# A change to a kernel

A Trainium2 kernel in raw Bass. Each change is traced through the code before it is run; then its result is given, and at the end why.

## The inputs

From the reference program:

~~~python
D_MODEL = 1024
BATCH = 1
SEQ = 512
DEPTH = 1
DEC_BATCH = 1
DEC_SEQ = 64
PAST_LEN = 1024
CHUNK = 64
N_META = 16
POOL_W = D_MODEL // 2
POOL_WINDOWS = (2, 4, 8, 16)
N_POOL_GROUPS = len(POOL_WINDOWS)
POOL_GC = POOL_W // N_POOL_GROUPS
POOL_STATE = max(POOL_WINDOWS) - 1
SB_HEADS = 8
SB_HEAD_DIM = 64
ATTN_W = SB_HEADS * SB_HEAD_DIM
QBLOCK = 128
D_FF = 4 * D_MODEL
IN_W = POOL_W + 3 * ATTN_W + 2 * D_MODEL
LN_EPS = 1e-5
ALPHA = (2.0 * DEPTH) ** 0.25
BETA_INIT = (8.0 * DEPTH) ** -0.25
SB_SCALE = SB_HEAD_DIM ** -0.5
kernel_name = "hybrid_pool_stickbreak_streaming_step"
_drawn_inputs = setup_inputs
def setup_inputs(seed: int = 0) -> dict:
    key = jax.random.key(seed)
    ks = jax.random.split(key, 24)
    def nrm(k, shape, scale):
        return jax.random.normal(k, shape, jnp.float32) * scale
    return {
        "x_prompt": nrm(ks[0], (BATCH, SEQ, D_MODEL), 1.0),
        "x_sample": nrm(ks[1], (DEC_BATCH, DEC_SEQ, D_MODEL), 1.0),
        "cache_k": nrm(ks[2], (DEPTH, DEC_BATCH, PAST_LEN, SB_HEADS, SB_HEAD_DIM), 1.0),
        "cache_v": nrm(ks[3], (DEPTH, DEC_BATCH, PAST_LEN, SB_HEADS, SB_HEAD_DIM), 1.0),
        "state_pool": nrm(ks[4], (DEPTH, DEC_BATCH, POOL_STATE, POOL_W), 1.0),
        "meta": nrm(ks[5], (N_META, D_MODEL), 1.0),
        "ln_in_g": 1.0 + nrm(ks[6], (D_MODEL,), 0.05),
        "ln_in_b": nrm(ks[7], (D_MODEL,), 0.02),
        "w_in": nrm(ks[8], (DEPTH, D_MODEL, IN_W), D_MODEL ** -0.5),
        "b_in": nrm(ks[9], (DEPTH, IN_W), 0.02),
        "w_pool_grp": nrm(ks[10], (DEPTH, N_POOL_GROUPS, POOL_GC, POOL_GC), POOL_GC ** -0.5),
        "pool_scale": 1.0 + nrm(ks[11], (DEPTH, POOL_W), 0.1),
        "w_br_pool": nrm(ks[12], (DEPTH, POOL_W, D_MODEL), POOL_W ** -0.5 * BETA_INIT),
        "w_br_attn": nrm(ks[13], (DEPTH, ATTN_W, D_MODEL), ATTN_W ** -0.5 * BETA_INIT),
        "w_out": nrm(ks[14], (DEPTH, D_MODEL, D_MODEL), D_MODEL ** -0.5 * BETA_INIT),
        "b_out": nrm(ks[15], (DEPTH, D_MODEL), 0.02),
        "ln1_g": 1.0 + nrm(ks[16], (DEPTH, D_MODEL), 0.05),
        "ln1_b": nrm(ks[17], (DEPTH, D_MODEL), 0.02),
        "w_mlp1": nrm(ks[18], (DEPTH, D_MODEL, D_FF), D_MODEL ** -0.5 * BETA_INIT),
        "b_mlp1": nrm(ks[19], (DEPTH, D_FF), 0.02),
        "w_mlp2": nrm(ks[20], (DEPTH, D_FF, D_MODEL), D_FF ** -0.5 * BETA_INIT),
        "b_mlp2": nrm(ks[21], (DEPTH, D_MODEL), 0.02),
        "ln2_g": 1.0 + nrm(ks[22], (DEPTH, D_MODEL), 0.05),
        "ln2_b": nrm(ks[23], (DEPTH, D_MODEL), 0.02),
    }
def setup_inputs(seed=0):
    import zlib
    import numpy as np
    out = dict(_drawn_inputs(seed))
    spreads = {}
    factors = {'cache_k': 8.0,
     'cache_v': 3.957,
     'state_pool': 4.142,
     'ln_in_b': 2.737,
     'pool_scale': 3.919,
     'b_out': 3.435,
     'ln1_b': 2.84,
     'b_mlp1': 6.828,
     'b_mlp2': 3.356,
     'ln2_b': 2.912}
    for name, (base, spread) in spreads.items():
        noise = np.random.default_rng([zlib.crc32(name.encode()), seed]).standard_normal(out[name].shape)
        drawn = base * np.exp(spread * noise) if base else spread * noise
        out[name] = __import__('jax').numpy.asarray(drawn.astype(out[name].dtype))
    for name, factor in factors.items():
        out[name] = (out[name] * factor).astype(out[name].dtype)
    return out
~~~

## The kernel

This version passes the check below. Parts that the changes do not touch are left out, as marked.

~~~python
from contextlib import ExitStack
import concourse.bass as bass
from concourse import mybir
F32 = mybir.dt.float32
F32R = mybir.dt.float32r
BF16 = mybir.dt.bfloat16
ALU = mybir.AluOpType
ACT = mybir.ActivationFunctionType
P = 128
D_MODEL, META, SEQ, DEC, PAST = 1024, 16, 512, 64, 1024
HEADS, HD = 8, 64
ATTN_W, POOL_W, D_FF = HEADS * HD, 512, 4096
POOL_WINDOWS = (2, 4, 8, 16)
STATE = max(POOL_WINDOWS) - 1
T = META + SEQ + DEC
TA = SEQ + DEC
HT, HA = T // 2, TA // 2
KC = D_MODEL // P
PAIRS = HEADS // 2
ALPHA = 2.0 ** 0.25
SB_SCALE = HD ** -0.5
LN_EPS = 1e-5
NEG = -1.0e30
BANK = 512
# ... lines 25 to 29 left out
RAW, SPLIT = 4, 2
# ... lines 31 to 36 left out
GROUPS, OPS = 4, 7
# ... lines 38 to 54 left out
V_BIN, V_PSCALE, V_BOUT = 0, 32, 36
V_LNIN_G, V_LNIN_B, V_LN1_G, V_LN1_B, V_LN2_G, V_LN2_B = 44, 52, 60, 68, 76, 84
V_B1, V_B2, V_COUNT = 92, 124, 132
C_U, C_Q, C_K, C_GATE = 0, 4, 8, 16
# ... lines 59 to 93 left out
LAG = 4
# ... lines 95 to 102 left out
def encoder_step(nc, x, wstream, w2_d, vecs_d, bv_d, kc_d, vc_d, state_d, wpool_d, y_out, k_out, v_out, s_out):
    with ExitStack() as ctx:
        base = 16512
        def sb(name, shape, dt, at):
            return nc.alloc_sbuf_tensor_at(name, [P] + shape, dt, offset=base + 4 * at)
        def sem(name):
            return ctx.enter_context(nc.semaphore(name))
# ... lines 110 to 126 left out
        wpool = sb("wpool", [4, P], F32, 19232)
        A0 = 19744
        kcache = sb("kcache", [PAIRS, PAST], F32, A0)
        vcache = sb("vcache", [8, ATTN_W], F32, A0 + 4096)
# ... lines 131 to 143 left out
        inv_d = sb("inv_d", [P], F32, A0 + 32832)
# ... lines 145 to 163 left out
        stay_hi = [sb(f"stay_hi{i}", [2, UNIT], F32R, A0 + at) for i, at in enumerate((4608, 9216, 18432))]
        stay_lo = [sb(f"stay_lo{i}", [2, UNIT], F32R, A0 + at + 2 * UNIT) for i, at in enumerate((4608, 9216, 18432))]
        r1 = sb("r1", [KC, TA], F32, A0)
        sum1, sumsq1, var1, rstd1, mean1 = (
            sb(name, [TA], F32, A0 + 27968 + i * TA)
            for i, name in enumerate(("sum1", "sumsq1", "var1", "rstd1", "mean1")))
# ... lines 170 to 175 left out
        sum2, sumsq2, var2, rstd2, mean2 = (
            sb(name, [TA], F32, A0 + 23040 + i * TA)
            for i, name in enumerate(("sum2", "sumsq2", "var2", "rstd2", "mean2")))
        sq2 = sb("sq2", [2, TA], F32, A0 + 23040 + 5 * TA)
        first_r2 = sb("first_r2", [TA], F32R, A0 + 23040 + 7 * TA)
        k2_hi = sb("k2_hi", [UNIT], F32R, A0 + 16192)
        k2_lo = sb("k2_lo", [UNIT], F32R, A0 + 17216)
# ... lines 183 to 193 stand in the diff
        lin = ctx.enter_context(nc.psum_tensor("lin", [P, 2, BANK], F32))
        small = ctx.enter_context(nc.psum_tensor("small", [P, BANK], F32))
        zf = z[:, :, :].rearrange("p b n -> p (b n)")
        vecs_in, bv_in, wpool_in = sem("vecs_in"), sem("bv_in"), sem("wpool_in")
        kc_in, vc_in, state_in = sem("kc_in"), sem("vc_in"), sem("state_in")
        x_in = [[sem(f"x_in{h}_{k}") for k in range(KC // 2)] for h in range(2)]
        unit_in = [sem(f"unit_in{s}") for s in range(RAW)]
        hi_split, lo_split = sem("hi_split"), sem("lo_split")
        half_done, unit_done = sem("half_done"), sem("unit_done")
        bank_free = [sem("bank_free0"), sem("bank_free1")]
        made, consts = sem("made"), sem("consts")
        q_zero, bq8_done = sem("q_zero"), sem("bq8_done")
        v_ready, k_stored, v_stored, s_stored, y_stored = (
            sem("v_ready"), sem("k_stored"), sem("v_stored"), sem("s_stored"), sem("y_stored"))
        qk_done, abs_done, expn_done, ln_done, sp_done = (
            sem("qk_done"), sem("abs_done"), sem("expn_done"), sem("ln_done"), sem("sp_done"))
        sphi_done, splo_done, run_done, tri_done, w_done, pv_done = (
            sem("sphi_done"), sem("splo_done"), sem("run_done"), sem("tri_done"), sem("w_done"), sem("pv_done"))
        attn_hi_done, attn_lo_done = sem("attn_hi_done"), sem("attn_lo_done")
        win_done, ust_done, pooled = sem("win_done"), sem("ust_done"), sem("pooled")
        pool_mm, pool_scaled, pool_hi_done, pool_lo_done = (
# ... lines 215 to 224 stand in the diff
            sem("n1_prep1"), sem("n1_prep"), sem("n1_first"), sem("n1_shift"), sem("n1_d0"))
        n1_sq, n1_sum, n1_sumsq, n1_terms = sem("n1_sq"), sem("n1_sum"), sem("n1_sumsq"), sem("n1_terms")
        n1_msq, n1_mean, n1_var, n1_guess, n1_rstd = (
            sem("n1_msq"), sem("n1_mean"), sem("n1_var"), sem("n1_guess"), sem("n1_rstd"))
        n1_centred_v, n1_centred_g, n1_scaled, n1_hi, n1_lo = (
            sem("n1_centred_v"), sem("n1_centred_g"), sem("n1_scaled"), sem("n1_hi"), sem("n1_lo"))
        ones_made = sem("ones_made")
        r2_based, b2_made = sem("r2_based"), sem("b2_made")
        set_in = [[sem(f"set_in{e}_{i}") for i in range(4)] for e in range(2)]
        s_made, s_hi, s_lo, op_done, r_added = (
            sem("s_made"), sem("s_hi"), sem("s_lo"), sem("op_done"), sem("r_added"))
        t_made, ones_2_made = sem("t_made"), sem("ones_2_made")
        n2_first, n2_shift, n2_d0, n2_terms = sem("n2_first"), sem("n2_shift"), sem("n2_d0"), sem("n2_terms")
        n2_sq, n2_sum, n2_sumsq = ([sem(f"{n}{h}") for h in range(2)] for n in ("n2_sq", "n2_sum", "n2_sumsq"))
        n2_msq, n2_mean, n2_var, n2_guess, n2_rstd = (
            sem("n2_msq"), sem("n2_mean"), sem("n2_var"), sem("n2_guess"), sem("n2_rstd"))
        n2_centred_v, n2_centred_g, n2_scaled, n2_out = (
            sem("n2_centred_v"), sem("n2_centred_g"), sem("n2_scaled"), sem("n2_out"))
        f_hi_done, f_sq_done, f_lo_done = sem("f_hi_done"), sem("f_sq_done"), sem("f_lo_done")
        class Norm:
            def __init__(self, name, width, r_at, tmp_at, g, b, col, direct, by_dve, sq_slots=2):
# ... lines 246 to 257 left out
                self.s = {s: sem(f"{name}_{s}") for s in names}
# ... lines 259 to 269 left out
                return z[:, 2, 0:self.hw] if h == 0 else small[:, 0:self.hw]
            def mean_bank(self, h):
                return z[:, h, 0:self.hw]
            def sq_bank(self, h):
                return xo[:, h, 0:self.hw]
# ... lines 275 to 281 stand in the diff
            if m < 2:
                return whi[:, m, :], wlo[:, m, :]
            return (k2_hi[:, :], k2_lo[:, :]) if m == 2 else (k3_hi[:, :], k3_lo[:, :])
        def r0_mean(h):
# ... lines 286 to 295 stand in the diff
        def f_op(o, i, part):
            return f_ops[:, PAIR_AT[i], o, part, :]
        def op_home(o):
            if o % 3 == 0:
                return third_hi[:, :], third_lo[:, :]
# ... lines 301 to 358 left out
        def v_bank(t):
            return xo[:, t, :] if t < 2 else lin[:, t - 2, :] if t < 4 else small[:, :]
        @block.sync
        def _(sp):
            def load_unit(q4, j, first=False):
                if not first:
                    sp.wait_ge(lo_split, (q4 - 1) * RAW + j + 1)
                sp.dma_start(raw[:, j, :], wstream[q4 * RAW + j]).then_inc(unit_in[j], 16)
            for h in range(2):
# ... lines 368 to 382 stand in the diff
            def load_set(s, g, i):
                sp.dma_start(w_set[g % 2][:, i, :], w2_d[s, g, i]).then_inc(set_in[g % 2][i], 16)
            for s in range(2):
                end = U_MLP1[s] + PASS_UNITS[s]
                for i, u in ((AL, end - 4), (DE, end - 3), (BE, end - 2), (GA, end - 2)):
                    sp.wait_ge(lo_split, u + 1)
                    load_set(s, 0, i)
                sp.wait_ge(f_lo_done, F_TILES * (s + 1))
                for i in (BE, AL, DE, GA):
                    load_set(s, 1, i)
                for g in range(2, GROUPS):
                    o = OPS * (GROUPS * s + g - 2)
                    sp.wait_ge(s_made, 4 * (GROUPS * s + g - 2) + 4)
                    load_set(s, g, BE)
                    sp.wait_ge(s_lo, o + 5)
                    load_set(s, g, AL)
                    sp.wait_ge(s_lo, o + 6)
                    load_set(s, g, DE)
                    sp.wait_ge(s_lo, o + 7)
                    load_set(s, g, GA)
                sp.wait_ge(s_lo, OPS * (GROUPS * s + 3))
                for j in range(RAW):
                    load_unit((U_MLP1[s + 1]) // RAW, j, first=True)
                with sp.Fori(U_MLP1[s + 1] // RAW + 1, (U_MLP1[s + 1] + PASS_UNITS[s + 1]) // RAW + 2 * s) as q4:
                    for j in range(RAW):
                        load_unit(q4, j)
            for h in range(2):
                for k in range(KC):
                    sp.wait_ge(n2_out, KC * h + k + 1)
                    sp.dma_start(y_out[:, k, half(h)], r2[:, k, half(h)]).then_inc(y_stored, 16)
            sp.wait_ge(y_stored, 2 * 16 * KC)
            sp.wait_ge(k_stored, 16)
            sp.wait_ge(v_stored, 32)
            sp.wait_ge(s_stored, 16)
        @block.tensor
        def _(pe):
            def split_ready(q4, j):
                pe.wait_ge(lo_split, 4 * q4 + j + 1)
# ... lines 421 to 444 left out
            def linear_pair(u, n, hi, lo, col, hw, chunk_ready=None, between=None):
# ... lines 446 to 448 left out
                for h in range(2):
# ... lines 450 to 456 left out
                    for e, k in steps:
# ... lines 458 to 462 left out
                        if chunk_ready is not None and e == 0:
# ... lines 464 to 467 left out
                        if (h, e, k) == (1, 0, 2) and between is not None:
                            between()
            def norm_shift(ln, h):
                pe.matmul(ln.shift_bank(h), inv_d[:, :], ln.r[:, 0, ln.cols(h)], start=True, stop=True)\
                    .then_inc(ln.s["shift_mm"], 1)
            def norm_sums(ln, h):
                c = ln.cols(h)
                if ln.direct:
                    pe.wait_ge(ln.s["sum"], ln.direct - 1)
                    pe.matmul(ln.mean_bank(h), inv_d[:, :], ln.sum[:, 0, c], start=True, stop=False)
                    pe.wait_ge(ln.s["sumsq"], ln.direct - 1)
                    pe.matmul(ln.sq_bank(h), inv_d[:, :], ln.sumsq[:, 0, c], start=True, stop=False)
                for i, k in enumerate(range(ln.direct, KC)):
                    pe.wait_ge(*ln.d_ready(h, i))
                    pe.matmul(ln.mean_bank(h), inv_d[:, :], ln.r[:, k, c], start=(k == 0), stop=(k == KC - 1))
# ... lines 483 to 511 stand in the diff
                        if k == 0:
                            pe.wait_ge(lo_split, m0 + 1)
                            if 2 * h + m0 // 2:
                                pe.wait_ge(bank_free[0], N_K + 2 * h + m0 // 2)
                        pe.wait_ge(n0_lo, KC * h + k + 1)
                        last = keys_half(m0, h, k)
                        if k == KC - 1:
                            last.then_inc(done, 1)
                    if k >= LAG:
                        if k == LAG:
                            pe.wait_ge(lo_split, m0 + 2)
# ... lines 523 to 532 stand in the diff
            for m in range(4):
                linear(1, m, N_Q + m, h_hi, h_lo, META, HA)
            def values():
                for j in range(4):
                    split_ready(2, j)
# ... lines 538 to 548 left out
            def linear_half(u, h):
                if u < U_GATE:
                    n, col, hw = N_U + u - U_U, 0, HT
# ... lines 552 to 562 left out
            def scores(i):
                if i == 0:
                    pe.wait_ge(kc_in, 16)
                    pe.wait_ge(made, 11)
# ... lines 567 to 628 left out
            def weighted_values(i):
                pe.wait_ge(w_done, 2 * i + 1)
                if i < 3:
                    if i == 0:
                        pe.wait_ge(vc_in, 16)
# ... lines 634 to 821 left out
            def end_half(m, h):
                home = end_home(m)
                bank, before = out_bank(m, h)
                if h == 0:
                    pe.wait_ge(lo_split, U_MLP2 + m + 1)
# ... lines 827 to 853 left out
        def _(act):
            def apart():
                act.wait_ge(consts, 1)
            def split(q4, j):
# ... lines 858 to 860 left out
                nc.scalar.activation(whi[:, j % SPLIT, :], raw[:, j, :], ACT.Copy).then_inc(hi_split, 1)
            def split_kept(u, home, free):
                act.wait_ge(unit_in[u % RAW], 16 * (u // RAW + 1))
                act.wait_ge(unit_done, free)
                nc.scalar.activation(home[0], raw[:, u % RAW, :], ACT.Copy).then_inc(hi_split, 1)
            def split_next(q4, j):
                split(q4 + (j + 1) // 4, (j + 1) % 4)
            def split_end(m):
                u = U_MLP2 + m
                act.wait_ge(unit_in[u % RAW], 16 * (u // RAW + 1))
                act.wait_ge(unit_done, U_MLP2 + (-1, 0, 0, 0, 1, 2, 0, 0)[m])
                nc.scalar.activation(end_home(m)[0], raw[:, u % RAW, :], ACT.Copy).then_inc(hi_split, 1)
# ... lines 873 to 883 left out
            def square_half(ln, k, h):
# ... lines 885 to 887 left out
                nc.scalar.activation(ln.sq[:, k % 2, ln.cols(h)], ln.r[:, k, ln.cols(h)], ACT.Square)\
                    .then_inc(ln.s["half_sq"], 1)
            def mean_out(ln, h):
                act.wait_ge(*ln.count("terms", h, ln.terms))
                nc.scalar.activation(ln.var[:, 0, ln.cols(h)], ln.mean_bank(h), ACT.Square)\
                    .then_inc(ln.s["msq"], 1)
                nc.scalar.activation(ln.mean[:, 0, ln.cols(h)], ln.mean_bank(h), ACT.Copy)\
                    .then_inc(ln.s["mean"], 1)
            def root(ln, h):
# ... lines 897 to 899 left out
                nc.scalar.activation(rstd, ln.var[:, 0, c], ACT.Ln).then_inc(ln.s["guess"], 1)
# ... lines 901 to 903 left out
                nc.scalar.activation(ln.sumsq[:, 0, c], rstd, ACT.Square).then_inc(ln.s["guess"], 1)
            def norm_hi(ln, k, h):
                act.wait_ge(*ln.count("scaled", h, k + 1))
                c = ln.cols(h)
                out = h_hi[:, k, ln.col + c.start:ln.col + c.stop]
# ... lines 909 to 931 stand in the diff
                nc.scalar.activation(guess0[:, c], rstd0[:, c], ACT.Square).then_inc(n0_guess, 1)
            def norm0_hi(k, h):
                act.wait_ge(n0_scaled, KC * h + k + 1)
                nc.scalar.activation(h_hi[:, k, half0(h)], r0[:, k, half0(h)], ACT.Identity, bias=vec(V_LNIN_B + k))\
                    .then_inc(n0_hi, 1)
            def split_keys(m):
                act.wait_ge(unit_in[m], 16)
                nc.scalar.activation(key_home(m)[0], raw[:, m, :], ACT.Copy).then_inc(hi_split, 1)
            def key_out(m, h):
                if h:
                    act.wait_ge(unit_done, U_K + m + 1)
                else:
# ... lines 944 to 977 stand in the diff
            norm0_hi(2, 1)
            norm0_hi(3, 1)
            key_out(3, 0)
            for k in range(4, KC):
                norm0_hi(k, 1)
# ... lines 983 to 985 left out
            nc.scalar.activation(whi[:, 0, :], raw[:, 0, :], ACT.Copy).then_inc(hi_split, 1)
# ... lines 987 to 989 left out
            for m in range(4):
                split_next(1, m)
                act.wait_ge(half_done, N_Q + m + 1)
                nc.scalar.activation(q_t[:, m, 0:HA], lin[:, 0, 0:HA], ACT.Identity, bias=bq8[:, m:m + 1],
                                     scale=SB_SCALE).then_inc(bank_free[0], 1)
            act.wait_ge(made, 7)
            nc.scalar.activation(tri_r[:, :], tri[:, :], ACT.Copy)
            nc.scalar.activation(below_r[:, :], below[:, :], ACT.Copy).then_inc(consts, 1)
# ... lines 998 to 1008 left out
            def logarithm(i, p):
# ... lines 1010 to 1012 left out
                nc.scalar.activation(at, at, ACT.Ln, bias=1.0).then_inc(ln_done, 1)
# ... lines 1014 to 1021 left out
            def pool_output_hi():
                act.wait_ge(pool_scaled, 5)
                act.wait_ge(k_stored, 16)
                nc.scalar.activation(pool_hi[:, :, 0:SEQ], u_t[:, :, META:UP], ACT.Copy).then_inc(pool_hi_done, 1)
                nc.scalar.activation(pool_hi[:, :, SEQ:TA], u_t[:, :, UP + STATE:UT], ACT.Copy)\
                    .then_inc(pool_hi_done, 1)
            def sums_hi(i):
                for p, (a, b) in enumerate(pieces(i)):
# ... lines 1030 to 1038 left out
                    nc.scalar.activation(out, src, ACT.Copy).then_inc(sphi_done, 1)
# ... lines 1040 to 1049 left out
            def head_out_hi(i):
# ... lines 1051 to 1053 left out
                if i == 2:
                    for e in range(2):
                        rows = slice(64 * e, 64 * e + 64)
                        src = small[rows, :].rearrange("p (c n) -> p c n", c=PAIRS)[:, :, 64 * e:64 * e + 64]
                        nc.scalar.activation(attn_hi[rows, :, SEQ:TA], src, ACT.Copy).then_inc(attn_hi_done, 1)
                else:
                    nc.scalar.activation(attn_hi[:, (i - 3) // 2, 0:SEQ], pair_out, ACT.Copy).then_inc(attn_hi_done, 1)
            def after_half(u, h):
                if h:
                    split((u + 2) // 4, (u + 2) % 4)
                elif u < U_GATE:
                    m = u - U_U
                    act.wait_ge(half_done, N_U + m + 1)
                    nc.scalar.activation(u_t[:, m, 0:HT], lin[:, 0, 0:HT], ACT.Identity,
                                         bias=vec(V_BIN + C_U + m)).then_inc(bank_free[0], 1)
                else:
                    m = u - U_GATE
                    act.wait_ge(half_done, N_GATE + m + 1)
                    nc.scalar.activation(gates[:, m // KC, m % KC, 0:HA], lin[:, 0, 0:HA], ACT.Identity,
                                         bias=vec(V_BIN + C_GATE + m)).then_inc(bank_free[0], 1)
# ... lines 1074 to 1114 left out
            def residual_hi(m):
                act.wait_ge(bank_free[0], N_BR + m + 1)
                act.wait_ge(bank_free[1], N_BR + m + 1)
                nc.scalar.activation(r1[:, m, :], h_hi[:, m, META:T].bitcast(F32), ACT.Identity,
                                     bias=vec(V_BOUT + m), scale=ALPHA).then_inc(n1_prep1, 1)
# ... lines 1120 to 1163 left out
            def norm1_hi(k, h):
                act.wait_ge(n1_scaled, KC * h + k + 1)
                nc.scalar.activation(h_hi[:, k, META + h * HA:META + (h + 1) * HA], r1[:, k, half(h)], ACT.Identity,
                                     bias=vec(V_LN1_B + k)).then_inc(n1_hi, 1)
# ... lines 1168 to 1314 left out
            def square2(m, h):
# ... lines 1316 to 1318 left out
                nc.scalar.activation(sq2[:, m % 2, half(h)], r2[:, m, half(h)], ACT.Square).then_inc(n2_sq[h], 1)
            def mean2_out(h):
                act.wait_ge(n2_terms, h + 1)
                nc.scalar.activation(var2[:, half(h)], r2_mean(h), ACT.Square).then_inc(n2_msq, 1)
                nc.scalar.activation(mean2[:, half(h)], r2_mean(h), ACT.Copy).then_inc(n2_mean, 1)
            def root2(h):
                c = half(h)
                act.wait_ge(n2_var, 2 * h + 2)
                nc.scalar.activation(rstd2[:, c], var2[:, c], ACT.Ln).then_inc(n2_guess, 1)
# ... lines 1328 to 1330 left out
                nc.scalar.activation(sumsq2[:, c], rstd2[:, c], ACT.Square).then_inc(n2_guess, 1)
# ... lines 1332 to 1364 left out
        def _(dve):
            tt = nc.vector.tensor_tensor
            stt = nc.vector.scalar_tensor_tensor
            def split(q4, j):
                dve.wait_ge(hi_split, 4 * q4 + j + 1)
                tt(wlo[:, j % SPLIT, :], raw[:, j, :], whi[:, j % SPLIT, :].bitcast(F32), ALU.subtract)\
                    .then_inc(lo_split, 1)
            def split_next(q4, j):
                split(q4 + (j + 1) // 4, (j + 1) % 4)
            def split_end(m):
                u, home = U_MLP2 + m, end_home(m)
                dve.wait_ge(hi_split, u + 1)
                tt(home[1], raw[:, u % RAW, :], home[0].bitcast(F32), ALU.subtract).then_inc(lo_split, 1)
            def split_kept(u, home):
                dve.wait_ge(hi_split, u + 1)
                tt(home[1], raw[:, u % RAW, :], home[0].bitcast(F32), ALU.subtract).then_inc(lo_split, 1)
            def norm_shift(ln, h):
                dve.wait_ge(ln.s["shift_mm"], h + 1)
                nc.vector.tensor_scalar(ln.shift[:, 0, ln.cols(h)], ln.shift_bank(h), D_MODEL / P, None,
                                        ALU.mult).then_inc(ln.s["shift"], 1)
# ... lines 1385 to 1403 left out
            def inverse(ln, h):
                c = ln.cols(h)
                dve.wait_ge(*ln.count("guess", h, 3))
                stt(out=ln.sumsq[:, 0, c], in0=ln.var[:, 0, c], scalar=-0.5, in1=ln.sumsq[:, 0, c],
                    op0=ALU.mult, op1=ALU.mult).then_inc(ln.s["rstd"], 1)
                dve.wait_ge(*ln.count("rstd", h, 1))
                stt(out=ln.rstd[:, 0, c], in0=ln.sumsq[:, 0, c], scalar=1.5, in1=ln.rstd[:, 0, c],
                    op0=ALU.add, op1=ALU.mult).then_inc(ln.s["rstd"], 1)
                dve.wait_ge(*ln.count("rstd", h, 2))
            def norm_scale(ln, k, h):
# ... lines 1414 to 1418 left out
                stt(out=ln.r[:, k, c], in0=ln.r[:, k, c], scalar=vec(ln.g + k), in1=ln.rstd[:, 0, c],
                    op0=ALU.mult, op1=ALU.mult).then_inc(ln.s["scaled"], 1)
            def norm_lo(ln, k, h):
# ... lines 1422 to 1424 left out
                stt(out=h_lo[:, k, cc], in0=ln.r[:, k, c], scalar=vec(ln.b + k), in1=h_hi[:, k, cc].bitcast(F32),
                    op0=ALU.add, op1=ALU.subtract).then_inc(ln.s["lo"], 1)
            def scale_half(ln, h, between=None):
                for k in range(KC):
                    norm_scale(ln, k, h)
                    if k:
                        norm_lo(ln, k - 1, h)
# ... lines 1432 to 1472 stand in the diff
                stt(out=h_lo[:, k, half0(h)], in0=r0[:, k, half0(h)], scalar=vec(V_LNIN_B + k),
                    in1=h_hi[:, k, half0(h)].bitcast(F32), op0=ALU.add, op1=ALU.subtract).then_inc(n0_lo, 1)
            def split_keys(m):
                home = key_home(m)
# ... lines 1477 to 1512 stand in the diff
                scale0(k, 1)
                norm0_lo(k - 1, 1)
            norm0_lo(7, 1)
            nc.vector.tensor_scalar(bq8[:, :], vecs[:, V_BIN + C_Q:V_BIN + C_Q + 4], SB_SCALE, None, ALU.mult)\
                .then_inc(bq8_done, 1)
            def add_bias(out, src, col, freed=None):
                op = nc.vector.tensor_scalar(out, src, vec(col), None, ALU.add)
                if freed is not None:
# ... lines 1521 to 1523 left out
            for m in range(4):
                split_next(1, m)
                dve.wait_ge(unit_done, U_Q + m + 1)
                nc.vector.tensor_scalar(q_t[:, m, HA:SEQ], lin[:, 1, 0:SEQ - HA], vec(V_BIN + C_Q + m), SB_SCALE,
                                        ALU.add, ALU.mult)
                for e in range(2):
                    rows = slice(64 * e, 64 * e + 64)
                    last = nc.vector.tensor_scalar(q_s[rows, 2 * m + e, :], lin[rows, 1, SEQ - HA:HA],
                                                   vecs[rows, V_BIN + C_Q + m:V_BIN + C_Q + m + 1], SB_SCALE,
                                                   ALU.add, ALU.mult)
                last.then_inc(bank_free[1], 1)
            def softplus(i):
                n = pieces_before(i)
                def add(out, term, first):
# ... lines 1538 to 1543 left out
                    tt(out, out, term, ALU.add).then_inc(run_done, 1)
# ... lines 1545 to 1610 left out
            def values_out():
                dve.wait_ge(unit_done, U_V + 4)
                dve.wait_ge(bv_in, 16)
                for t in (2, 3, 4, 0, 1):
                    tt(v_t[:, t, :], v_bank(t), bv[:, :], ALU.add).then_inc(v_ready, 1)
# ... lines 1616 to 1821 left out
            def weight_sum(s, g, n):
                w, done = w_set[g % 2], GROUPS * s + g
# ... lines 1824 to 1897 left out
            def add_half(m, h):
                bank, _ = out_bank(m, h)
# ... lines 1900 to 1903 left out
                tt(r2[:, m, half(h)], lin[:, bank, 0:HA], r2[:, m, half(h)], ALU.add).then_inc(bank_free[bank], 1)
            def first_shifted2(h):
                dve.wait_ge(n2_shift, h + 1)
                tt(r2[:, 0, half(h)], r2_shift(h), r2[:, 0, half(h)], ALU.add).then_inc(n2_d0, 1)
            def variance2(h):
# ... lines 1909 to 1913 left out
                nc.vector.tensor_scalar(var2[:, c], var2[:, c], LN_EPS, None, ALU.max).then_inc(n2_var, 1)
            def centre2(h):
                dve.wait_ge(n2_mean, h + 1)
                for k in range(BY_DVE2[h]):
                    tt(r2[:, k, half(h)], r2[:, k, half(h)], r2_mean(h), ALU.subtract).then_inc(n2_centred_v, 1)
# ... lines 1919 to 1927 left out
            def scale2(k, h):
# ... lines 1929 to 1932 left out
                stt(out=r2[:, k, half(h)], in0=r2[:, k, half(h)], scalar=vec(V_LN2_G + k), in1=r2_shift(h),
                    op0=ALU.mult, op1=ALU.mult).then_inc(n2_scaled, 1)
# ... lines 1935 to 1962 left out
            variance2(1)
            centre2(1)
            inverse2(1)
            for k in range(KC):
                scale2(k, 1)
# ... lines 1968 to 1974 stand in the diff
                for k in range(max(first, ln.by_dve[h]), stop):
                    nc.gpsimd.tensor_tensor(ln.r[:, k, c], ln.r[:, k, c], ln.mean[:, 0, c], ALU.subtract)\
                        .then_inc(ln.s["centred_g"], 1)
            def lo_part(u):
# ... lines 1979 to 2002 stand in the diff
            pool.wait_ge(made, 5)
            nc.gpsimd.affine_select(out=tri[:, :], in_=tri[:, :], compare_op=ALU.is_ge, fill=0.0, base=0,
                                    pattern=[[-1, P]], channel_multiplier=1).then_inc(made, 1)
            nc.gpsimd.affine_select(out=below[:, :], in_=below[:, :], compare_op=ALU.is_ge, fill=0.0, base=-1,
                                    pattern=[[1, P]], channel_multiplier=-1).then_inc(made, 1)
            nc.gpsimd.affine_select(out=ident[:, :], in_=ident[:, :], compare_op=ALU.not_equal, fill=1.0, base=0,
# ... lines 2009 to 2014 stand in the diff
                                    base=-1, pattern=[[1, P]], channel_multiplier=-1).then_inc(made, 1)
            lead = UP - META - TAIL
            nc.gpsimd.affine_select(out=mask_tail[:, :], in_=mask_tail[:, :], compare_op=ALU.is_ge, fill=NEG,
                                    base=-lead, pattern=[[0, META]], channel_multiplier=1)
            nc.gpsimd.affine_select(out=mask_new[:, :, :], in_=mask_new[:, :, :], compare_op=ALU.is_ge, fill=NEG,
# ... lines 2020 to 2022 left out
            nc.gpsimd.affine_select(out=mask_tail[:, :], in_=mask_tail[:, :], compare_op=ALU.is_ge, fill=NEG,
                                    base=lead - 1, pattern=[[1, META]], channel_multiplier=-1).then_inc(made, 1)
            nc.gpsimd.affine_select(out=mask_new[:, :, :], in_=mask_new[:, :, :], compare_op=ALU.is_ge, fill=NEG,
                                    base=P - DEC - 1, pattern=[[0, HEADS], [1, DEC]], channel_multiplier=-1)\
                .then_inc(made, 1)
# ... lines 2028 to 2036 left out
            pool.dma_start(v_out[4 * P:T, :], v_t[4 * P - TAIL:P, 4, :]).then_inc(v_stored, 16)
# ... lines 2038 to 2042 left out
            done = 2
            for g, w in enumerate(POOL_WINDOWS):
                src, reach = u_t[:, g, :], 1
                while reach < w:
# ... lines 2047 to 2050 left out
                    pool.wait_ge(win_done, done)
# ... lines 2052 to 2055 left out
                pool.wait_ge(win_done, done)
# ... lines 2057 to 2060 left out
                if g < 3:
                    last.then_inc(win_done, 1)
                    done += 1
                    pool.wait_ge(win_done, done)
            last.then_inc(pooled, 1)
            pool.dma_start(s_out, ust[:, :, :]).then_inc(s_stored, 16)
            def add_chunk(ln, k, par):
                pool.wait_ge(ln.s["d"], k + 1)
                first = isinstance(k, int) and k == 1
# ... lines 2070 to 2180 left out
~~~

## The check

Each version is built for the chip and then run in the instruction-level simulator with its race detector on. The run must end, and the outputs must be finite and agree with the reference within bounds. A version can fail by a data race, a semaphore race, a deadlock, NaN or inf, wrong values, a read of memory that it has not written, or a refusal by the build. The simulator fills memory that was never written with NaN and refuses most reads of bytes that still belong to an earlier tile.

## Change 1, to the kernel above

~~~diff
--- before.py
+++ after.py
@@ -183,11 +183,11 @@
         k3_hi = sb("k3_hi", [UNIT], F32R, A0 + 8192)
         k3_lo = sb("k3_lo", [UNIT], F32R, A0 + 31776)
         r0 = sb("r0", [KC, T], F32, A0 + 18752)
-        var0, rstd0, mean0, guess0 = (
-            sb(name, [T], F32, A0 + 23488 + i * T) for i, name in enumerate(("var0", "rstd0", "mean0", "guess0")))
-        pair0 = sb("pair0", [KC // 2, T], F32, A0 + 23488 + 4 * T)
-        sq0 = sb("sq0", [6, T], F32, A0 + 23488 + 8 * T)
-        ones_f = sb("ones_f", [P], F32, 18824)
+        rstd0, guess0 = (sb(name, [T], F32, A0 + 23488 + i * T) for i, name in enumerate(("rstd0", "guess0")))
+        mean0 = sb("mean0", [HT], F32, A0 + 23488 + 2 * T)
+        pair0 = sb("pair0", [KC // 2, HT], F32, A0 + 23488 + 3 * T)
+        sq0 = sb("sq0", [KC, T], F32, A0 + 23488 + 5 * T)
+        eps0 = sb("eps0", [1], F32, 18824)
         z = ctx.enter_context(nc.psum_tensor("z", [P, 5, BANK], F32))
         xo = z[:, 3:5, :]
         pair_out = z[:, 4, :]
@@ -215,10 +215,9 @@
             sem("pool_mm"), sem("pool_scaled"), sem("pool_hi_done"), sem("pool_lo_done"))
         sig_done, br_summed, mix_hi_done, mix_lo_done = (
             sem("sig_done"), sem("br_summed"), sem("mix_hi_done"), sem("mix_lo_done"))
-        pair_added, pair_sq_added = sem("pair_added"), sem("pair_sq_added")
-        n0_shift, n0_sq, n0_terms, n0_d = sem("n0_shift"), sem("n0_sq"), sem("n0_terms"), sem("n0_d")
-        n0_msq, n0_mean, n0_var, n0_guess, n0_rstd = (
-            sem("n0_msq"), sem("n0_mean"), sem("n0_var"), sem("n0_guess"), sem("n0_rstd"))
+        pair_added = sem("pair_added")
+        n0_summed, n0_sq, n0_sq_v, n0_terms = sem("n0_summed"), sem("n0_sq"), sem("n0_sq_v"), sem("n0_terms")
+        n0_mean, n0_guess, n0_rstd = sem("n0_mean"), sem("n0_guess"), sem("n0_rstd")
         n0_centred_v, n0_centred_g, n0_scaled, n0_hi, n0_lo = (
             sem("n0_centred_v"), sem("n0_centred_g"), sem("n0_scaled"), sem("n0_hi"), sem("n0_lo"))
         n1_prep1, n1_prep, n1_first, n1_shift, n1_d0 = (
@@ -275,7 +274,10 @@
         block = ctx.enter_context(nc.Block())
         def vec(col):
             return vecs[:, bass.ds(col, 1)]
-        BY_DVE0 = (5, 4)
+        BY_DVE0 = (6, 8)
+        SQ_ACT0 = (0, 1, 2, 6, 3, 4)
+        SQ_DVE0 = (5, 7)
+        WARM = 14
         def half0(h):
             return slice(h * HT, (h + 1) * HT)
         def key_home(m):
@@ -286,10 +288,8 @@
             return z[:, h, 0:HT]
         def r0_sq(h):
             return xo[:, h, 0:HT]
-        def r0_shift(h):
+        def r0_rstd(h):
             return z[:, 2, 0:HT] if h == 0 else small[:, 0:HT]
-        def sq0_slot(k):
-            return k % 6
         KEPT2 = 2
         BY_DVE2 = (4, 6)
         ADDS2 = (7, 6)
@@ -368,15 +368,16 @@
                 for k in range(KC // 2):
                     c = half0(h)
                     sp.dma_start(r0[:, 2 * k:2 * k + 2, c], x[:, 2 * k:2 * k + 2, c]).then_inc(x_in[h][k], 16)
-            for j in range(RAW):
-                load_unit(0, j, first=True)
+                for j in range(2 * h, 2 * h + 2):
+                    load_unit(0, j, first=True)
+            load_unit(1, 0)
+            load_unit(1, 1)
             sp.dma_start(bv[:, :], bv_d).then_inc(bv_in, 16)
             sp.dma_start(kcache[:, :, :], kc_d).then_inc(kc_in, 16)
-            load_unit(1, 0)
-            load_unit(1, 1)
-            sp.dma_start(vcache[:, :, :], vc_d).then_inc(vc_in, 16)
             load_unit(1, 2)
             load_unit(1, 3)
+            sp.dma_start(vcache[:, :, :], vc_d).then_inc(vc_in, 16)
+            sp.dma_start(wpool[:, :, :], wpool_d).then_inc(wpool_in, 16)
             with sp.Fori(2, (U_MLP1[0] + PASS_UNITS[0]) // RAW) as q4:
                 for j in range(RAW):
                     load_unit(q4, j)
@@ -483,29 +484,35 @@
                     pe.wait_ge(*ln.count("half_sq", h, i + 1))
                     pe.matmul(ln.sq_bank(h), inv_d[:, :], ln.sq[:, k % 2, c], start=(k == 0), stop=(k == KC - 1))\
                         .then_inc(ln.s["terms"], 1)
-            def x_shift(h):
-                pe.wait_ge(x_in[h][0], 16)
-                pe.matmul(r0_shift(h), ones_f[:, :], r0[:, 0, half0(h)], start=True, stop=True).then_inc(n0_shift, 1)
-            def pair_sums(h, p):
-                c, start, stop = half0(h), p == 0, p == KC // 2 - 1
-                pe.wait_ge(pair_added, h * (KC // 2) + p + 1)
-                pe.matmul(r0_mean(h), inv_d[:, :], pair0[:, p, c], start=start, stop=stop)
-                pe.wait_ge(pair_sq_added, h * (KC // 2) + p + 1)
-                pe.matmul(r0_sq(h), inv_d[:, :], sq0[:, sq0_slot(2 * p), c], start=start, stop=stop)\
-                    .then_inc(n0_terms, 1)
-            pe.wait_ge(made, 2)
-            x_shift(0)
-            pair_sums(0, 0)
-            x_shift(1)
-            for p in range(1, KC // 2):
-                pair_sums(0, p)
+            def warm():
+                pe.matmul(lin[:, 1, 0:P], inv_d[:, :], inv_d[:, :], start=True, stop=True)
+            def square_sum(h, slot, first, last):
+                op = pe.matmul(r0_sq(h), inv_d[:, :], sq0[:, slot, half0(h)], start=first, stop=last)
+                if last:
+                    op.then_inc(n0_terms, 1)
+            pe.wait_ge(made, 1)
+            for _ in range(WARM):
+                warm()
+            for p in range(KC // 2):
+                pe.wait_ge(pair_added, p + 1)
+                op = pe.matmul(r0_mean(0), inv_d[:, :], pair0[:, p, :], start=p == 0, stop=p == KC // 2 - 1)
+            op.then_inc(n0_summed, 1)
+            for n, k in enumerate(SQ_ACT0):
+                pe.wait_ge(n0_sq, n + 1)
+                square_sum(0, k, n == 0, False)
+            pe.wait_ge(n0_sq_v, 3)
+            square_sum(0, SQ_DVE0[0], False, True)
+            for k in range(KC):
+                pe.wait_ge(x_in[1][k // 2], 16)
+                op = pe.matmul(r0_mean(1), inv_d[:, :], r0[:, k, half0(1)], start=k == 0, stop=k == KC - 1)
+            op.then_inc(n0_summed, 1)
             def keys_half(m, h, k):
                 w_h, w_l = key_home(m)
                 out, c = lin[:, m % 2, 0:HT], half0(h)
                 pe.matmul(out, w_h[:, bass.ts(k, P)], h_hi[:, k, c], start=k == 0, stop=False)
                 pe.matmul(out, w_h[:, bass.ts(k, P)], h_lo[:, k, c], start=False, stop=False)
                 return pe.matmul(out, w_l[:, bass.ts(k, P)], h_hi[:, k, c], start=False, stop=k == KC - 1)
-            def keys_pair(m0, h):
+            def keys_pair(m0, h, between=None):
                 done = unit_done if h else half_done
                 for k in range(KC + LAG):
                     if k < KC:
@@ -523,10 +530,14 @@
                             if 2 * h + m0 // 2:
                                 pe.wait_ge(bank_free[1], N_K + 2 * h + m0 // 2)
                         last = keys_half(m0 + 1, h, k - LAG)
-                last.then_inc(done, 1)
-            keys_pair(0, 0)
-            for p in range(KC // 2):
-                pair_sums(1, p)
+                        if k == KC + LAG - 1:
+                            last.then_inc(done, 1)
+                    if between is not None and 1 <= k <= KC:
+                        between(k - 1)
+            def square_sum1(k):
+                pe.wait_ge(n0_sq, len(SQ_ACT0) + k + 1)
+                square_sum(1, k, k == 0, k == KC - 1)
+            keys_pair(0, 0, square_sum1)
             keys_pair(2, 0)
             keys_pair(0, 1)
             keys_pair(2, 1)
@@ -909,23 +920,19 @@
                 nc.scalar.activation(out, ln.r[:, k, c], ACT.Identity, bias=vec(ln.b + k))\
                     .then_inc(ln.s["hi"], 1)
             act.dma_start(vecs[:, :], vecs_d).then_inc(vecs_in, 16)
-            act.dma_start(wpool[:, :, :], wpool_d).then_inc(wpool_in, 16)
             use_tables(EXP_AND_LN)
+            def centred0(k, h):
+                if k < BY_DVE0[h]:
+                    act.wait_ge(n0_centred_v, BY_DVE0[0] * h + k + 1)
+                else:
+                    act.wait_ge(n0_centred_g, k - BY_DVE0[h] + 1)
             def square0(k, h):
-                act.wait_ge(n0_d, KC * h + k + 1)
-                if k >= 6:
-                    act.wait_ge(n0_terms, h * (KC // 2) + 1)
-                elif h and k < 2:
-                    act.wait_ge(n0_terms, KC // 2)
-                nc.scalar.activation(sq0[:, sq0_slot(k), half0(h)], r0[:, k, half0(h)], ACT.Square).then_inc(n0_sq, 1)
-            def mean0_out(h):
-                act.wait_ge(n0_terms, (h + 1) * (KC // 2))
-                nc.scalar.activation(var0[:, half0(h)], r0_mean(h), ACT.Square).then_inc(n0_msq, 1)
-                nc.scalar.activation(mean0[:, half0(h)], r0_mean(h), ACT.Copy).then_inc(n0_mean, 1)
+                centred0(k, h)
+                nc.scalar.activation(sq0[:, k, half0(h)], r0[:, k, half0(h)], ACT.Square).then_inc(n0_sq, 1)
             def root0(h):
                 c = half0(h)
-                act.wait_ge(n0_var, 2 * h + 2)
-                nc.scalar.activation(rstd0[:, c], var0[:, c], ACT.Ln).then_inc(n0_guess, 1)
+                act.wait_ge(n0_terms, h + 1)
+                nc.scalar.activation(rstd0[:, c], r0_sq(h), ACT.Ln, bias=eps0[:, :]).then_inc(n0_guess, 1)
                 act.wait_ge(n0_guess, 3 * h + 1)
                 nc.scalar.activation(rstd0[:, c], rstd0[:, c], ACT.Exp, scale=-0.5).then_inc(n0_guess, 1)
                 act.wait_ge(n0_guess, 3 * h + 2)
@@ -944,34 +951,25 @@
                     act.wait_ge(half_done, N_K + m + 1)
                 nc.scalar.activation(k_t[:, m, half0(h)], lin[:, m % 2, 0:HT], ACT.Identity,
                                      bias=vec(V_BIN + C_K + m)).then_inc(bank_free[m % 2], 1)
-            for k in range(KC):
+            act.wait_ge(n0_summed, 1)
+            nc.scalar.activation(mean0[:, :], r0_mean(0), ACT.Copy).then_inc(n0_mean, 1)
+            for k in SQ_ACT0:
                 square0(k, 0)
             split_keys(0)
             split_keys(1)
-            mean0_out(0)
-            for k in range(3):
-                square0(k, 1)
+            act.wait_ge(made, 2)
             root0(0)
             act.wait_ge(vecs_in, 16)
             norm0_hi(0, 0)
-            square0(3, 1)
-            norm0_hi(1, 0)
-            square0(4, 1)
-            norm0_hi(2, 0)
-            square0(5, 1)
-            norm0_hi(3, 0)
-            split_keys(2)
-            norm0_hi(4, 0)
-            norm0_hi(5, 0)
-            norm0_hi(6, 0)
-            norm0_hi(7, 0)
-            split_keys(3)
+            for k in range(1, KC):
+                norm0_hi(k, 0)
+                square0(k - 1, 1)
+                if k in (4, 6):
+                    split_keys(k // 2)
+            square0(7, 1)
             key_out(0, 0)
-            square0(6, 1)
-            square0(7, 1)
+            root0(1)
             key_out(1, 0)
-            mean0_out(1)
-            root0(1)
             norm0_hi(0, 1)
             norm0_hi(1, 1)
             key_out(2, 0)
@@ -1432,41 +1430,46 @@
                     if between is not None:
                         between(k)
                 norm_lo(ln, KC - 1, h)
-            def shifted0(k, h):
+            def add_pair(p):
+                dve.wait_ge(x_in[0][p], 16)
+                tt(pair0[:, p, :], r0[:, 2 * p, half0(0)], r0[:, 2 * p + 1, half0(0)], ALU.add).then_inc(pair_added, 1)
+            def centre0(k, h):
                 if k == 0:
-                    dve.wait_ge(n0_shift, h + 1)
-                dve.wait_ge(x_in[h][k // 2], 16)
-                tt(r0[:, k, half0(h)], r0[:, k, half0(h)], r0_shift(h), ALU.subtract).then_inc(n0_d, 1)
-            def add_pair_sq(p, h):
-                c, slot = half0(h), sq0_slot(2 * p)
-                dve.wait_ge(n0_sq, KC * h + 2 * p + 2)
-                tt(sq0[:, slot, c], sq0[:, slot, c], sq0[:, slot + 1, c], ALU.add).then_inc(pair_sq_added, 1)
-            def variance0(h):
-                c = half0(h)
-                dve.wait_ge(n0_msq, h + 1)
-                stt(out=var0[:, c], in0=r0_sq(h), scalar=LN_EPS, in1=var0[:, c], op0=ALU.add, op1=ALU.subtract)\
-                    .then_inc(n0_var, 1)
-                dve.wait_ge(n0_var, 2 * h + 1)
-                nc.vector.tensor_scalar(var0[:, c], var0[:, c], LN_EPS, None, ALU.max).then_inc(n0_var, 1)
-            def centre0(h):
-                dve.wait_ge(n0_mean, h + 1)
-                for k in range(BY_DVE0[h]):
-                    tt(r0[:, k, half0(h)], r0[:, k, half0(h)], r0_mean(h), ALU.subtract).then_inc(n0_centred_v, 1)
+                    dve.wait_ge(n0_summed, h + 1)
+                if k == 0 and h == 0:
+                    dve.wait_ge(n0_mean, 1)
+                tt(r0[:, k, half0(h)], r0[:, k, half0(h)], r0_mean(h), ALU.subtract).then_inc(n0_centred_v, 1)
+            def squares_0():
+                a, b = SQ_DVE0
+                dve.wait_ge(n0_centred_v, BY_DVE0[0])
+                tt(sq0[:, a, half0(0)], r0[:, a, half0(0)], r0[:, a, half0(0)], ALU.mult).then_inc(n0_sq_v, 1)
+                dve.wait_ge(n0_centred_g, KC - BY_DVE0[0])
+                tt(sq0[:, b, half0(0)], r0[:, b, half0(0)], r0[:, b, half0(0)], ALU.mult).then_inc(n0_sq_v, 1)
+                dve.wait_ge(n0_sq_v, 2)
+                tt(sq0[:, a, half0(0)], sq0[:, a, half0(0)], sq0[:, b, half0(0)], ALU.add).then_inc(n0_sq_v, 1)
             def inverse0(h):
-                c = half0(h)
+                c, out = half0(h), r0_rstd(h)
+                dve.wait_ge(n0_guess, 3 * h + 1)
+                nc.vector.tensor_scalar(out, r0_sq(h), LN_EPS, -0.5, ALU.add, ALU.mult).then_inc(n0_rstd, 1)
                 dve.wait_ge(n0_guess, 3 * h + 3)
-                stt(out=guess0[:, c], in0=var0[:, c], scalar=-0.5, in1=guess0[:, c], op0=ALU.mult, op1=ALU.mult)\
-                    .then_inc(n0_rstd, 1)
-                dve.wait_ge(n0_rstd, 2 * h + 1)
-                stt(out=r0_shift(h), in0=guess0[:, c], scalar=1.5, in1=rstd0[:, c], op0=ALU.add, op1=ALU.mult)\
-                    .then_inc(n0_rstd, 1)
-                dve.wait_ge(n0_rstd, 2 * h + 2)
+                dve.wait_ge(n0_rstd, 3 * h + 1)
+                tt(out, out, guess0[:, c], ALU.mult).then_inc(n0_rstd, 1)
+                dve.wait_ge(n0_rstd, 3 * h + 2)
+                stt(out=out, in0=out, scalar=1.5, in1=rstd0[:, c], op0=ALU.add, op1=ALU.mult).then_inc(n0_rstd, 1)
+                dve.wait_ge(n0_rstd, 3 * h + 3)
+            def square_taken0(k, h):
+                if h:
+                    return n0_sq, len(SQ_ACT0) + k + 1
+                if k in SQ_DVE0:
+                    return n0_sq_v, SQ_DVE0.index(k) + 1
+                return n0_sq, SQ_ACT0.index(k) + 1
             def scale0(k, h):
                 if k < BY_DVE0[h]:
                     dve.wait_ge(n0_centred_v, BY_DVE0[0] * h + k + 1)
                 else:
-                    dve.wait_ge(n0_centred_g, (KC - BY_DVE0[0]) * h + k - BY_DVE0[h] + 1)
-                stt(out=r0[:, k, half0(h)], in0=r0[:, k, half0(h)], scalar=vec(V_LNIN_G + k), in1=r0_shift(h),
+                    dve.wait_ge(n0_centred_g, k - BY_DVE0[h] + 1)
+                dve.wait_ge(*square_taken0(k, h))
+                stt(out=r0[:, k, half0(h)], in0=r0[:, k, half0(h)], scalar=vec(V_LNIN_G + k), in1=r0_rstd(h),
                     op0=ALU.mult, op1=ALU.mult).then_inc(n0_scaled, 1)
             def norm0_lo(k, h):
                 dve.wait_ge(n0_hi, KC * h + k + 1)
@@ -1477,36 +1480,23 @@
                 dve.wait_ge(hi_split, m + 1)
                 tt(home[1], raw[:, m, :], home[0].bitcast(F32), ALU.subtract).then_inc(lo_split, 1)
             for p in range(KC // 2):
-                shifted0(2 * p, 0)
-                shifted0(2 * p + 1, 0)
-                if p:
-                    add_pair_sq(p - 1, 0)
-            add_pair_sq(3, 0)
-            for k in range(KC):
-                shifted0(k, 1)
-            variance0(0)
-            centre0(0)
+                add_pair(p)
+            for k in range(BY_DVE0[0]):
+                centre0(k, 0)
+            squares_0()
+            split_keys(0)
             inverse0(0)
             dve.wait_ge(vecs_in, 16)
             scale0(0, 0)
-            scale0(1, 0)
-            for k in range(2, KC):
-                norm0_lo(k - 2, 0)
+            for k in range(1, KC):
                 scale0(k, 0)
-                if k == 3:
-                    dve.wait_ge(lo_split, 2)
-                    add_pair_sq(0, 1)
-                if k == 5:
-                    add_pair_sq(1, 1)
-                if k == 6:
-                    add_pair_sq(2, 1)
-            norm0_lo(6, 0)
+                centre0(k - 1, 1)
+                norm0_lo(k - 1, 0)
+            centre0(7, 1)
             norm0_lo(7, 0)
+            dve.wait_ge(lo_split, 2)
             split_keys(2)
-            add_pair_sq(3, 1)
             split_keys(3)
-            variance0(1)
-            centre0(1)
             inverse0(1)
             scale0(0, 1)
             for k in range(1, KC):
@@ -1968,7 +1958,7 @@
         @block.gpsimd
         def _(pool):
             nc.gpsimd.memset(inv_d[:, :], 1.0 / D_MODEL).then_inc(made, 1)
-            nc.gpsimd.memset(ones_f[:, :], 1.0 / P).then_inc(made, 1)
+            nc.gpsimd.memset(eps0[:, :], LN_EPS).then_inc(made, 1)
             def centre(ln, h, first=0, stop=KC):
                 pool.wait_ge(*ln.count("mean", h, 1))
                 c = ln.cols(h)
@@ -1979,24 +1969,12 @@
                 pool.wait_ge(hi_split, u + 1)
                 nc.gpsimd.tensor_tensor(wlo[:, u % SPLIT, :], raw[:, u % RAW, :],
                                         whi[:, u % SPLIT, :].bitcast(F32), ALU.subtract).then_inc(lo_split, 1)
-            def add_pair(p, h):
-                c = half0(h)
-                pool.wait_ge(n0_d, KC * h + 2 * p + 2)
-                nc.gpsimd.tensor_tensor(pair0[:, p, c], r0[:, 2 * p, c], r0[:, 2 * p + 1, c], ALU.add)\
-                    .then_inc(pair_added, 1)
-            def centre0(h):
-                pool.wait_ge(n0_mean, h + 1)
-                for k in range(BY_DVE0[h], KC):
-                    nc.gpsimd.tensor_tensor(r0[:, k, half0(h)], r0[:, k, half0(h)], mean0[:, half0(h)], ALU.subtract)\
-                        .then_inc(n0_centred_g, 1)
-            for p in range(KC // 2):
-                add_pair(p, 0)
-            lo_part(0)
+            pool.wait_ge(n0_mean, 1)
+            for k in range(BY_DVE0[0], KC):
+                nc.gpsimd.tensor_tensor(r0[:, k, half0(0)], r0[:, k, half0(0)], mean0[:, :], ALU.subtract)\
+                    .then_inc(n0_centred_g, 1)
+            pool.wait_ge(lo_split, 1)
             lo_part(1)
-            centre0(0)
-            for p in range(KC // 2):
-                add_pair(p, 1)
-            centre0(1)
             nc.gpsimd.memset(tri[:, :], -1.0).then_inc(made, 1)
             nc.gpsimd.memset(below[:, :], -1.0).then_inc(made, 1)
             nc.gpsimd.memset(ident[:, :], 0.0).then_inc(made, 1)
@@ -2009,6 +1987,7 @@
                                     pattern=[[-1, P]], channel_multiplier=1).then_inc(made, 1)
             nc.gpsimd.memset(mask_diag[:, :], 0.0)
             nc.gpsimd.memset(mask_tail[:, :], 0.0)
+            pool.wait_ge(n0_guess, 4)
             nc.gpsimd.memset(mask_new[:, :, :], 0.0).then_inc(win_done, 1)
             pool.wait_ge(win_done, 1)
             nc.gpsimd.affine_select(out=mask_diag[:, :], in_=mask_diag[:, :], compare_op=ALU.is_ge, fill=NEG,
~~~

### Trace

1. Hunks in order.
   - SBUF: `rstd0`, `guess0`, `mean0`, `pair0`, `sq0` are re-laid out, `var0` goes, and `eps0` replaces `ones_f`.
   - Semaphores: `n0_summed` and `n0_sq_v` are new. `n0_shift`, `n0_d`, `n0_msq`, `n0_var`, `pair_sq_added` go.
   - Constants: `BY_DVE0=(6,8)`, `SQ_ACT0`, `SQ_DVE0`, `WARM`. `r0_shift` becomes `r0_rstd`.
   - SP: load order changes and `wpool` moves to SP.
   - PE: warm matmuls, true mean sums, square sums; the h=1 squares are interleaved in `keys_pair(0, 0)`.
   - ACT: `mean0` copy, squares, `Ln` with `eps0` bias, new order.
   - DVE: pair adds, centring, two squares, `inverse0` in PSUM, new order.
   - Pool: centres two chunks, `lo_part(1)`, earlier memsets, a wait `n0_guess` 4.

2. Space, in words relative to A0, with T=592 and HT=296. `rstd0` is 23488–24080, `guess0` to 24672, `mean0` to 24968. `pair0` is 25264–26448 and `sq0` is 26448–31184. `r0` ends at 23488. `k3_lo` begins at 31776 and `inv_d` at 32832. The old buffers reached 23488+14·592=31776, so the new set lies inside the old range. `eps0` takes one word of the former `ones_f`. No overlap is visible.

3. SP. `load_unit(1, 0)` waits `lo_split` 1 and `load_unit(1, 1)` waits 2. Could `bv`, `kcache` or `wpool` behind them close a cycle? `lo_split` 1 comes from the DVE `split_keys(0)`, 2 from pool `lo_part(1)`, 3 and 4 from the DVE `split_keys(2)` and `(3)`. Those need only `unit_in` from the first four loads, plus norm0. The consumers of `bv`, `kcache`, `vcache` and `wpool` come after the keys, so no cycle forms. Slot 0 is overwritten only after both of its readers have finished.

4. PE mean, h=0. `made` 1 means `inv_d` is written. The 14 warm matmuls write `lin` bank 1, which nobody reads before the `start=True` of `keys_half(1, ...)` on the same engine; the Trainium skill's TensorE page has MATMULs complete in program order. `pair0[:, p, :]` is read after `pair_added` p+1, for p=0..3, and the sum in z bank 0 ends with `n0_summed` 1. ACT copies bank 0 to `mean0` and increments `n0_mean`. DVE `centre0(0, 0)` waits both `n0_summed` 1 and `n0_mean` 1, so ACT and DVE do not read bank 0 together. Pool reads `mean0` in SBUF only, which is legal.

5. Does centring overwrite raw values still wanted? For h=0 the only raw readers are the DVE `add_pair`s. Their completion is carried by `pair_added` 4 into `n0_summed` 1. Pool writes chunks 6 and 7, and DVE writes 0..5. For h=1 PE reads `r0` directly after `x_in[1][k // 2]`; DVE waits `n0_summed` 2 before the first overwrite, and no other engine touches mean bank 1.

6. Squares, h=0. ACT order is 0,1,2,6,3,4. `centred0(6, 0)` waits `n0_centred_g` 1 and the others wait `n0_centred_v` k+1. DVE waits `n0_centred_v` 6 and squares 5, waits `n0_centred_g` 2 and squares 7, then waits `n0_sq_v` 2 and adds slot 7 into slot 5. PE takes `n0_sq` 1..6, then `n0_sq_v` 3 and slot 5 as the last. All eight chunks are counted once, and bank z3 ends with `n0_terms` 1.

7. `root0(0)`: `made` 2 covers `eps0`, and `n0_terms` 1 covers the bank. `Ln(var+eps)`, `Exp(-0.5·)` and `Square` give guesses 1, 2, 3, each with a wait before its dependent. DVE waits `n0_guess` 1 before reading the same bank z3, so there is no ACT/DVE collision. It writes -0.5(var+eps) to z2, waits `n0_rstd` 1 and `n0_guess` 3, multiplies by guess², waits 2, and forms (·+1.5)·guess. This is a Newton step for the inverse root. Each instruction has one PSUM tensor input and fp32 output, which is legal. For h=1 the values are `n0_terms` 2, guesses 4, 5, 6 and rstd 4, 5, 6, in banks z4 and `small`.

8. Could `scale0` overwrite a chunk before it is squared? `square_taken0` gives for h=0: k=0 `n0_sq` 1; k=3 `n0_sq` 5; k=5 `n0_sq_v` 1; k=6 `n0_sq` 4; k=7 `n0_sq_v` 2. Chunks 6 and 7 also wait `n0_centred_g` 1 and 2. For h=1, `n0_centred_v` is 6+k+1 and `n0_sq` is 6+k+1, total 14. Counts match `6 + KC`.

9. Interleave around k=1: DVE runs `scale0(1, 0)`, `centre0(0, 1)`, `norm0_lo(0, 0)`. ACT runs `norm0_hi(1, 0)`, `square0(0, 1)`. `norm0_lo(0, 0)` needs `n0_hi` 1, issued earlier. `centre0(0, 1)` needs PE's h=1 mean, which PE finishes before entering the keys. PE at k=1 waits `n0_lo` 2, then `between(0)` waits `n0_sq` 7. DVE meets `norm0_lo(1, 0)` at its k=2, after `scale0(2, 0)`; nothing there needs PE. Around k=4, ACT splits unit 2 from `unit_in[2]` into its own home. At the end, DVE runs `centre0(7, 1)` and `norm0_lo(7, 0)`, and ACT `square0(7, 1)`; PE k=8 runs `between(7)` with `n0_sq` 14 and raises `n0_terms` 2.

10. Is there a cycle through `key_out`? ACT `key_out(0, 0)` needs `half_done` for m=0, raised at PE k=7, whose earlier waits are `n0_lo` 8 and `n0_sq` up to 12. `root0(1)` needs only `n0_terms` 2 at PE k=8. `key_out(1, 0)` needs the second `half_done`, attached at k=11. `keys_pair(2, 0)` waits `bank_free[0]` 1, `lo_split` 3 and 4, then `bank_free[1]` 1. DVE `split_keys(2)` and `(3)` precede `inverse0(1)` and need `hi_split` 3 and 4, given in ACT's k=4 and 6 trips. No cycle.

11. `lo_split` has two writers. DVE raises 1; pool waits `lo_split` 1 and raises 2 after `hi_split` 2; DVE waits `lo_split` 2 before raising 3. Each value has one possible source. `n0_sq_v` and `n0_centred_g` have one engine each. `made` keeps its count: `inv_d`, `eps0`, then `tri`, `below`, `ident` to 5.

12. PSUM groups. During `keys_pair(0, 0)` PE alternates `lin` banks with z4, so the `start=True` of one cannot clear the other. DVE reads z1 and z2 then, and ACT reads neither z4 nor `lin` before `n0_terms` 2 or `half_done`. Later PE writes to `small` and z follow `n0_lo` 16, which follows the last rstd read.

13. Pool's removed `centre0(1)` carried a wait `n0_mean` 2, by which all h=1 square sums had ended. Could earlier memsets hit live norm0 buffers? `mask_new` is closed by `pool.wait_ge(n0_guess, 4)`, which the h=1 `Ln` raises, the last reader of `eps0`; it also implies `n0_terms` 2, so PE has finished with every `sq0` slot. `tri`, `below`, `ident`, `mask_diag` and `mask_tail` are written before that wait, and their addresses are left out. The placed wait separates `mask_new` from them, but the lines do not settle these homes.

14. Other moved writes: `k_t` from `key_out(0, 0)` is written while `sq0` is live in both orders, and the new buffers use only old norm0 bytes. Removed names do not recur in printed lines.

15. No fault follows from the printed lines. The riskiest access is the pool memset beside the live h=1 norm. For `mask_new` it is closed by `pool.wait_ge(n0_guess, 4)`; for the smaller masks only the hidden addresses could break it, as a data race. The forecast is that the version passes.

Verdict before the run: it passes the check (chance of passing: 80 in 100).

### Result

The version passed the check. It also gave the right result on a Trainium2 chip.

## Why change 1 passed

A near version failed with a data race:

~~~text
PsumBankConflict: PSUM bank conflict (core 0): DVE READ(z) and the earlier Activation READ(z) both use PSUM bank 0, partitions 0-31, and nothing orders them: the earlier instruction is Activation instruction #2 and engine DVE is only synchronized with Activation instructions through #0.
Prior Instruction I-5967 : ACT Activation wait:S[n0_summed]>=1 out=[dt.float32@mean0_135_set:[[296, 128], [1, 296]]] in=[dt.float32@z_set:[[2560, 128], [1, 296]], 0, 1, 0] func=ActivationFunctionType.Copy  update:S[n0_mean]++1
[cut]
~~~

From that version to this one:

~~~diff
--- before.py
+++ after.py
@@ -1437,5 +1437,6 @@
                 if k == 0:
                     dve.wait_ge(n0_summed, h + 1)
-                    dve.wait_ge(x_in[h][KC // 2 - 1], 16)
+                if k == 0 and h == 0:
+                    dve.wait_ge(n0_mean, 1)
                 tt(r0[:, k, half0(h)], r0[:, k, half0(h)], r0_mean(h), ALU.subtract).then_inc(n0_centred_v, 1)
             def squares_0():
@@ -1449,5 +1450,5 @@
             def inverse0(h):
                 c, out = half0(h), r0_rstd(h)
-                dve.wait_ge(n0_terms, h + 1)
+                dve.wait_ge(n0_guess, 3 * h + 1)
                 nc.vector.tensor_scalar(out, r0_sq(h), LN_EPS, -0.5, ALU.add, ALU.mult).then_inc(n0_rstd, 1)
                 dve.wait_ge(n0_guess, 3 * h + 3)
~~~

The easiest place to break was the first use of the h=0 mean. It sits in z bank 0, and once PE raises `n0_summed` both ACT and DVE may read it. ACT copies it out with `nc.scalar.activation(mean0[:, :], r0_mean(0), ACT.Copy).then_inc(n0_mean, 1)`, and DVE subtracts it in `centre0(0, 0)`.

The near version held DVE only by `dve.wait_ge(n0_summed, h + 1)` and an `x_in` wait. Neither follows the ACT copy, and the message names the ACT copy into `mean0` and a DVE read of `z`, both on `PSUM bank 0`; the DVE instruction itself is in the cut part, and `centre0` holds the only DVE reads of that bank in the printed norm0 code. The line `dve.wait_ge(n0_mean, 1)` under `if k == 0 and h == 0` puts the DVE read after the copy has completed. For h=1 no ACT copy exists, so no such wait is needed.

`inverse0` had the same shape. ACT's `Ln` and DVE's `tensor_scalar` both read `r0_sq(h)` once `n0_terms` is raised. `dve.wait_ge(n0_guess, 3 * h + 1)` now orders them. No message for that pair is printed, so that it too would have failed is inferred from the same rule.

The deciding rule comes from the message and from the Trainium skill's PSUM page: two different engines on one bank and 32-partition quadrant must be ordered, reads against reads included.

The trace in hindsight. Step 4 decided it, with step 7 for the second pair: they name the two ACT/DVE read pairs and the waits `n0_mean` 1 and `n0_guess` 1. Recounted: `sq0` ends at 31184, below the old 31776; `n0_sq` reaches 14; `between(7)` runs at PE k=8; the second `half_done` is raised at k=11.

Step 10's `bank_free[0]` 1 and `bank_free[1]` 1 leave out the offset `N_K`, whose value is not printed. Steps 13 and 14 rest on left-out addresses for the masks, `tri`, `below`, `ident` and `k_t`. The simulator pass settles that doubt for the checker; the chip gave the right result as well.

To carry over. When a change lets one engine use a PSUM result directly while another engine copies or transforms the same bank, check that the second reader waits on the first reader's completion, not only on the matmul's.
